# A change to a kernel

A Trainium2 kernel in Tile for eight cores. Each change is traced through the code before it is run; then its result is given, and at the end why.

## The inputs

From the reference program:

~~~python
D_MODEL = 1024
BATCH = 1
SEQ = 512
DEPTH = 2
RMS_EPS = 1e-5
SSD_EXPAND = 2
SSD_INNER = SSD_EXPAND * D_MODEL
SSD_HEAD_DIM = 64
SSD_HEADS = SSD_INNER // SSD_HEAD_DIM
SSD_STATE = 128
SSD_GROUPS = 4
SSD_HPG = SSD_HEADS // SSD_GROUPS
SSD_CONV = 4
SSD_CHUNK = 128
SSD_CONV_CH = SSD_INNER + 2 * SSD_GROUPS * SSD_STATE
ATTN_HEAD_DIM = 128
ATTN_KV_HEADS = D_MODEL // ATTN_HEAD_DIM
ATTN_PATTERNS = ((128, 1), (512, 4), (2048, 16))
ATTN_N_PAT = len(ATTN_PATTERNS)
ATTN_Q_HEADS = ATTN_N_PAT * ATTN_KV_HEADS
ATTN_OUT = ATTN_KV_HEADS * ATTN_HEAD_DIM
ATTN_BLOCK = 128
ROPE_THETA = 500000.0
ROPE_DIM = ATTN_HEAD_DIM // 4
FFN_HIDDEN = -(-8 * D_MODEL // (3 * 256)) * 256
_SEGMENTS = (SSD_INNER, SSD_CONV_CH, SSD_HEADS, ATTN_Q_HEADS * ATTN_HEAD_DIM,
             ATTN_OUT, ATTN_OUT, D_MODEL, D_MODEL)
IN_SPLITS = tuple(int(s) for s in np.cumsum(_SEGMENTS)[:-1])
N_IN = int(sum(_SEGMENTS))
kernel_name = "hybrid_ssd_dilated_attn_gated_block"
def setup_float32(seed: int = 0) -> dict:
    key = jax.random.key(0)
    ks = jax.random.split(key, 16)
    f32 = jnp.float32
    def dense(k, shape, fan_in):
        return jax.random.normal(k, shape, f32) * fan_in ** -0.5
    def gain(k, shape):
        return 1.0 + 0.02 * jax.random.normal(k, shape, f32)
    dt0 = jnp.exp(jax.random.uniform(ks[5], (DEPTH, SSD_HEADS), f32, math.log(1e-3), math.log(1e-1)))
    return {
        "x": jax.random.normal(ks[0], (BATCH, SEQ, D_MODEL), f32),
        "norm_mix": gain(ks[1], (DEPTH, D_MODEL)),
        "w_in": dense(ks[2], (DEPTH, D_MODEL, N_IN), D_MODEL),
        "conv_w": dense(ks[3], (DEPTH, SSD_CONV, SSD_CONV_CH), SSD_CONV),
        "conv_b": 0.02 * jax.random.normal(ks[4], (DEPTH, SSD_CONV_CH), f32),
        "dt_bias": dt0 + jnp.log(-jnp.expm1(-dt0)),
        "a_log": jnp.log(jax.random.uniform(ks[6], (DEPTH, SSD_HEADS), f32, 1.0, 16.0)),
        "d_skip": gain(ks[7], (DEPTH, SSD_HEADS)),
        "ssd_norm": gain(ks[8], (DEPTH, SSD_INNER)),
        "w_ssd_branch": dense(ks[9], (DEPTH, SSD_INNER, D_MODEL), SSD_INNER),
        "w_attn_branch": dense(ks[10], (DEPTH, ATTN_OUT, D_MODEL), ATTN_OUT),
        "w_out": dense(ks[11], (DEPTH, D_MODEL, D_MODEL), D_MODEL),
        "norm_ffn": gain(ks[12], (DEPTH, D_MODEL)),
        "w_gate_up": dense(ks[13], (DEPTH, D_MODEL, 2 * FFN_HIDDEN), D_MODEL),
        "w_down": dense(ks[14], (DEPTH, FFN_HIDDEN, D_MODEL), FFN_HIDDEN),
        "norm_final": gain(ks[15], (D_MODEL,)),
    }
def setup_float32(seed=0):
    import zlib
    import numpy as np
    out = dict(_drawn_inputs(seed))
    spreads = {}
    factors = {'d_skip': 6.041, 'ssd_norm': 3.761, 'norm_ffn': 2.96, 'norm_final': 2.858}
    for name, (base, spread) in spreads.items():
        noise = np.random.default_rng([zlib.crc32(name.encode()), seed]).standard_normal(out[name].shape)
        drawn = base * np.exp(spread * noise) if base else spread * noise
        out[name] = __import__('jax').numpy.asarray(drawn.astype(out[name].dtype))
    for name, factor in factors.items():
        out[name] = (out[name] * factor).astype(out[name].dtype)
    return out
def setup_inputs():
    return {k: jnp.asarray(v).astype(jnp.bfloat16) for k, v in setup_float32(0).items()}
~~~

## The kernel

This version passes the check below.

~~~python
import ml_dtypes
import numpy as np
import concourse.bass as bass
from concourse import mybir
A = mybir.AluOpType
F = mybir.ActivationFunctionType
X = mybir.AxisListType.X
BF = mybir.dt.bfloat16
F32 = mybir.dt.float32
I32 = mybir.dt.int32
D = 1024
S = 512
L = 2
T = 256
NH = S // T
EPS = 1e-5
FF = 2816
FC = FF // 8
FT = (128, 128, 96)
NEG = -1e30
ALL = (("core_a", "core_b", "hbm"),)
C8 = ("core_a", "core_b", "hbm")
def input_shard_spec():
    return {
        "dt_bias": (None, C8),
        "a_log": (None, C8),
        "d_skip": (None, C8),
        "ssd_norm": (None, C8),
        "w_ssd_branch": (None, None, C8),
        "w_attn_branch": (None, None, C8),
        "w_out": (None, None, C8),
        "norm_ffn": (None, C8),
        "w_down": (None, None, C8),
        "norm_final": (C8,),
    }
def _tables():
    i = np.arange(128)
    ident = np.eye(128, dtype=np.float32)
    upper = (i[:, None] <= i[None, :]).astype(np.float32)
    rot = np.zeros((128, 128), np.float32)
    for d in range(16):
        rot[d + 16, d] = 1.0
        rot[d, d + 16] = 1.0
    q = i[:, None]
    k = i[None, :]
    def bias(ok):
        return np.where(ok, 0.0, NEG).astype(np.float32)
    m1 = np.concatenate([bias(k >= q), bias(k <= q)], axis=1)
    def dil(n):
        same = (q - k) % n == 0
        return np.concatenate([bias(same)] * 3 + [bias(same & (k <= q))], axis=1)
    ones = np.ones((128, T), np.float32)
    bf = ml_dtypes.bfloat16
    cb = np.concatenate([ident, upper, rot, ones], axis=1).astype(bf)
    cm = np.concatenate([m1, dil(4), dil(16)], axis=1).astype(bf)
    cf = np.concatenate([ident, upper, np.ones((128, 128), np.float32)], axis=1)
    inv = 500000.0 ** (-np.arange(0, 32, 2, dtype=np.float32) / 32)
    ang = np.arange(S, dtype=np.float32)[:, None] * inv[None, :].astype(np.float32)
    cos, sin = np.cos(ang).T, np.sin(ang).T
    rope = np.stack([np.concatenate([cos, cos]), np.concatenate([-sin, sin])], axis=1)
    sel = np.zeros((8, 8), np.float32)
    for r in range(8):
        sel[r, r - r % 2] = sel[r, r - r % 2 + 1] = 1.0
    return cb, cm, cf, rope.astype(bf), sel
def kernel(tc, ins, outs):
    from contextlib import ExitStack
    with ExitStack() as es:
        es.enter_context(tc.nc.allow_low_precision(reason="bf16 activations"))
        _body(es, tc, ins, outs)
def _body(es, tc, ins, outs):
    nc = tc.nc
    V, SC, G, PE = nc.vector, nc.scalar, nc.gpsimd, nc.tensor
    GRP = [list(range(8))]
    pid = nc.partition_id()
    grp = pid // 2
    cp = es.enter_context(tc.sbuf_pool(name="const", bufs=1))
    wp = es.enter_context(tc.sbuf_pool(name="weights", bufs=2))
    lp = es.enter_context(tc.sbuf_pool(name="layer", bufs=2))
    ap = es.enter_context(tc.sbuf_pool(name="act", bufs=2))
    sp = es.enter_context(tc.sbuf_pool(name="small", bufs=4))
    pmm = es.enter_context(tc.psum_pool(name="pmm", bufs=3))
    pat = es.enter_context(tc.psum_pool(name="pat", bufs=1))
    pms = es.enter_context(tc.psum_pool(name="pms", bufs=2))
    cb_np, cm_np, cf_np, rope_np, sel_np = _tables()
    ready, last = {}, {}
    dma = [0.0]
    now = [0.0]
    live = {}
    SLOTS = {"mm": 3, "ms": 2, "sc": 1}
    busy = dict.fromkeys(("PE", "V", "SC", "G"), 0.0)
    def key(ap):
        return ap.tensor.name, ap.offset, tuple(ap.shape)
    def when(ap):
        k = key(ap)
        return ready.get(k, last.get(k[0], 0.0))
    def wrote(ap, t):
        k = key(ap)
        ready[k] = t
        last[k[0]] = max(last.get(k[0], 0.0), t)
    def is_ap(v):
        return hasattr(v, "tensor") and hasattr(v, "free_size")
    def elems(ap):
        n = 1
        for d in ap.shape[1:]:
            n *= d
        return n
    def dma_est(dst, run, t0=None):
        n = 1
        for d in dst.shape:
            n *= d
        begin = max(dma[0], now[0] + 1.5 if t0 is None else t0)
        dma[0] = begin + n * 2 / 360e3 * (2 if run < 256 else 1)
        k = dst.tensor.name
        last[k] = max(last.get(k, 0.0), dma[0] + 0.5)
    xr = ins["x"][0].rearrange("(t p) d -> p t d", p=128)
    xts = [ap.tile([128, 2, D], BF, name=f"xt{i}", tag=f"ya{i}", bufs=1) for i in range(2)]
    def load_x(t):
        dst = xts[t // 2][:, t % 2, :]
        dma_est(dst, 1024)
        nc.sync.dma_start(out=dst, in_=xr[:, t, :])
    warm = cp.tile([1, 1], F32, name="warm")
    V.memset(warm[:], 0.0)
    SC.activation(warm[:], warm[:], F.Exp)
    load_x(0)
    load_x(1)
    rown = ap.tile([8, 128], BF, name="rown", bufs=1)
    nc.scalar.dma_start(rown[:], ins["norm_mix"][0].rearrange("(a c) -> a c", c=128))
    cb = cp.tile([128, cb_np.shape[1]], BF, name="cb")
    nc.scalar.dma_start(cb[:], nc.inline_tensor(cb_np, name="cb_t")[:])
    ident, upper, rot = cb[:, 0:128], cb[:, 128:256], cb[:, 256:384]
    last[cb[:].tensor.name] = last[rown[:].tensor.name] = 4.2
    ones = cb[:, 384 : 384 + T]
    rows = ap.tile([10, 1024], BF, name="rows", tag="pr0", bufs=1)
    V.memset(rows[:], 0.0)
    cwv = ins["conv_w"][:, :, :].rearrange("l j n -> (l j) n")
    for q, (off, c) in enumerate(((pid * 256, 256), (grp * 128 + 2048, 128), (grp * 128 + 2560, 128))):
        o_ = (0, 256, 384)[q]
        nc.gpsimd.dma_start(rows[0:8, o_ : o_ + c], cwv[:, bass.ds(off, c)])
        nc.gpsimd.dma_start(rows[8:10, o_ : o_ + c], ins["conv_b"][:, bass.ds(off, c)])
    heads = cp.tile([128, 3, L, 4], F32, name="heads")
    for n, nm in enumerate(("dt_bias", "a_log", "d_skip")):
        nc.gpsimd.dma_start(
            heads[:, n, :, :],
            ins[nm][:, :].flatten().unsqueeze(0).to_broadcast([128, 8]).rearrange("p (l h) -> p l h", l=L),
        )
    nc.gpsimd.dma_start(rows[0:2, 512:768], ins["ssd_norm"][:, :])
    nc.gpsimd.dma_start(rows[0:2, 768:896], ins["norm_ffn"][:, :])
    nc.gpsimd.dma_start(rows[0:1, 896:1024], ins["norm_mix"][1:2, bass.ds(pid * 128, 128)])
    nc.gpsimd.dma_start(rows[1:2, 896:1024], ins["norm_final"][:].unsqueeze(0))
    rope = cp.tile([32, 2, S], BF, name="rope")
    sel = cp.tile([128, 8], F32, name="sel")
    nc.gpsimd.dma_start(
        out=sel[:], in_=nc.inline_tensor(sel_np, name="sel_t")[bass.ds(pid, 1), :].to_broadcast([128, 8])
    )
    last[rows[:].tensor.name] = last[sel[:].tensor.name] = 20.0
    last[heads[:].tensor.name] = 6.0
    cf = cp.tile([128, cf_np.shape[1]], F32, name="cf")
    cm = cp.tile([128, cm_np.shape[1]], BF, name="cm")
    xo = cp.tile([128, 4, 128], BF, name="xo")
    m1, m2, m3 = cm[:, 0:256], cm[:, 256:768], cm[:, 768:1280]
    identf, upperf, onesf = cf[:, 0:128], cf[:, 128:256], cf[:, 256:384]
    w_in = [ins["w_in"][l].rearrange("(k p) n -> p k n", p=128) for l in range(L)]
    W = [{}, {}]
    queue = []
    marks = {None}
    def use(l, name):
        while any(q[2] == (l, name) for q in queue):
            queue.pop(0)[1](None)
        return W[l][name]
    def start(l, name, shape, bufs, pieces, need=None):
        for n, (sl, src) in enumerate(pieces):
            def go(after, n=n, sl=sl, src=src):
                if n == 0:
                    W[l][name] = wp.tile(shape, BF, name="w_" + name, bufs=bufs)
                dst = sl(W[l][name])
                if after is not None:
                    V.tensor_copy(dst[(slice(0, 1),) + (0,) * (len(dst.shape) - 2) + (slice(0, 1),)], after)
                    busy["V"] += 0.07
                dma_est(dst, dst.shape[-1])
                nc.sync.dma_start(out=dst, in_=src)
            if l == 0:
                go(None)
            else:
                queue.append((need, go, (l, name)))
    def pump(after, n=1):
        for _ in range(n):
            if queue and queue[0][0] in marks:
                queue.pop(0)[1](after)
    def load_in(l, name, segs):
        pieces, o = [], 0
        for off, c in segs:
            pieces.append((lambda t, o=o, c=c: t[:, :, o : o + c], w_in[l][:, :, bass.ds(off, c)]))
            o += c
        start(l, name, [128, 8, o], 1, pieces, ("proj", 0, 1))
    def load_weights(l):
        load_in(l, "x", [(pid * 256 + 2048, 256)])
        load_in(l, "bc", [(grp * 128 + 4096, 128), (grp * 128 + 4608, 128)])
        load_in(l, "vdt", [(pid * 128 + 9248, 128), (pid * 4 + 5120, 4)])
        if l == 0:
            dma_est(cf[:], 384)
            nc.sync.dma_start(cf[:], nc.inline_tensor(cf_np, name="cf_t")[:])
            dma_est(rope[:], 512)
            nc.sync.dma_start(rope[:], nc.inline_tensor(rope_np, name="rope_t")[:])
        load_in(
            l, "qk",
            [(pid * 128 + 5152, 128), (pid * 128 + 6176, 128), (pid * 128 + 7200, 128), (pid * 128 + 8224, 128)],
        )
        if l == 0:
            dma_est(cm[:], 1280)
            nc.sync.dma_start(cm[:], nc.inline_tensor(cm_np, name="cm_t")[:])
            load_x(2)
            load_x(3)
        load_in(l, "z", [(pid * 256, 256)])
        load_in(l, "g", [(pid * 128 + 10272, 128), (pid * 128 + 11296, 128)])
        if l == 0:
            dma_est(xo[:], 128)
            nc.sync.dma_start(out=xo[:], in_=xr[:, :, bass.ds(pid * 128, 128)])
        for nm, key in (("att", "w_attn_branch"), ("o", "w_out")):
            src = ins[key][l].rearrange("(k p) n -> p k n", p=128)
            start(l, nm, [128, 8, 128], 2, [(lambda t: t[:], src)])
        src = ins["w_ssd_branch"][l].rearrange("(k p) n -> p k n", p=128)
        start(
            l, "ssd", [128, 16, 128], 2,
            [(lambda t, k=k: t[:, k : k + 8, :], src[:, k : k + 8, :]) for k in (0, 8)],
        )
        wgu = ins["w_gate_up"][l].rearrange("(k p) n -> p k n", p=128)
        start(
            l, "gu", [128, 8, 2, FC], 1,
            [(lambda t, g=g: t[:, :, g, :], wgu[:, :, bass.ds(pid * FC + g * FF, FC)]) for g in range(2)],
            ("ffn", 0, 1),
        )
        wd = ins["w_down"][l].rearrange("(r f) n -> f r n", r=8)
        start(
            l, "dn", [128, 8, 3, 128], 1,
            [
                (lambda t, i=i, c=c: t[:c, :, i, :], wd[i * 128 : i * 128 + c, :, :])
                for i, c in enumerate(FT)
            ],
            ("down", 0, 1),
        )
    load_weights(0)
    load_weights(1)
    par = cp.tile([128, 8, 10], F32, name="par")
    parn = cp.tile([128, 8], F32, name="parn")
    pn0 = pms.tile([128, 8], BF, name="ms")
    PE.transpose(pn0[:], rown[:], ident[:8, :8])
    V.tensor_copy(parn[:], pn0[:])
    def pc(i, r):
        return par[:, i, r : r + 1]
    def col(key, n=0):
        if key == "nm0":
            return parn[:, n : n + 1]
        if key == "nm":
            return pc(7, 0)
        if key == "fin":
            return pc(7, 1)
        return pc(4 + n, key[1]) if key[0] == "sn" else pc(6, key[1])
    half = cp.tile([128, 4, 10], F32, name="half")
    aneg = cp.tile([128, L, 4], F32, name="aneg")
    def do(eng, meth, *a, **k):
        aps = [v for v in list(a) + list(k.values()) if is_ap(v)]
        n = max(elems(v) for v in aps)
        wide = any(v.dtype == F32 and elems(v) > 16 for v in aps)
        ptr = sum(1 for v in aps[1:] if elems(v) == 1)
        if eng is PE:
            n = elems(a[0])
            f32 = any(v.dtype == F32 for v in aps[1:])
            name, cost, lat = "PE", n * 0.00051 * (4 if f32 else 1) + 0.002, 0.2
        elif eng is V:
            f = 1.04 if wide or meth in ("scalar_tensor_tensor", "tensor_reduce") else 0.55
            if meth == "tensor_scalar" and ptr:
                f = max(f, 0.75)
            name, cost, lat = "V", 0.068 + n * f * 0.001, 0.13
        elif eng is SC:
            name, cost, lat = "SC", 0.05 + n * 0.00084 + (0.093 if ptr else 0), 0.2
        else:
            name, cost, lat = "G", 0.07 + n * 0.002, 0.2
        outs_ = [a[0]] + ([k["accum_out"]] if "accum_out" in k else [])
        yield "op", name, max((when(v) for v in aps), default=0.0)
        t = now[0] + cost
        busy[name] = t
        for v in outs_:
            wrote(v, t + lat)
        r_ = getattr(eng, meth)(*a, **k)
        print('EST', getattr(r_,'ins',r_).name, name, round(now[0],3), round(cost,3), meth, a[0].tensor.name)
    def spare(tag):
        return sorted(live.setdefault(tag, [0.0] * SLOTS[tag]))
    def psum(pool, shape, dt, tag):
        yield "slot", tag
        free = spare(tag)
        t0 = free.pop(0)
        live[tag] = free
        t = pool.tile(shape, dt, name=tag)
        last[t[:].tensor.name] = t0
        return t
    def free(tag):
        live[tag].append(now[0] + 0.5)
    def allgather(dst, src, pat_, hf):
        yield "op", "G", when(src)
        n = 1
        for d in dst.shape:
            n *= d
        start = max(now[0] + 0.9, dma[0])
        end = start + n * 2 / 360e3
        dma[0] = end
        busy["G"] = now[0] + 0.15
        wrote(dst, end + 0.8)
        print('EST', 'AG', 'DMA', round(now[0],3), round(end+0.8-now[0],3), 'ag', dst.tensor.name)
        with tc.collective(replica_groups=GRP, shared_outs=[dst], sems=1, stream=hf) as cc:
            inc = cc.remote_dma_broadcast_einops(dst, src, remote_sem=cc.sems[0], repeat=pat_)
            cc.wait_inc(cc.sems[0], inc, acquire=[dst])
    def tmp(shape, dt, name, hf, bufs=1):
        return ap.tile(shape, dt, name=name, tag=f"{name}{hf}", bufs=bufs)
    def tiny(shape, name, hf, dt=F32):
        return sp.tile(shape, dt, name=name, tag=f"{name}{hf}", bufs=2)
    def params():
        prow = yield from psum(pmm, [128, 8, 16], BF, "mm")
        for i in range(8):
            yield from do(PE, "transpose", prow[:, i, 0:10], rows[:, i * 128 : (i + 1) * 128], ident[:10, :10])
        yield from do(V, "tensor_copy", par[:], prow[:, :, 0:10])
        free("mm")
        yield from do(V, "tensor_scalar", half[:], par[:, 0:4, :], 0.5, None, A.mult)
        yield from do(SC, "activation", aneg[:], heads[:, 1, :, :], F.Exp)
        yield from do(V, "tensor_scalar", aneg[:], aneg[:], -1.0, None, A.mult)
    def rsqrt(v, w, hf):
        y = tiny([128, w], "rs_y", hf)
        yield from do(V, "tensor_scalar", y[:].bitcast(I32), v.bitcast(I32), -0.5, float(0x5F3759DF), A.mult, A.add)
        for _ in range(2):
            t = tiny([128, w], "rs_t", hf)
            yield from do(V, "tensor_tensor", t[:], y[:], y[:], A.mult)
            yield from do(V, "scalar_tensor_tensor", t[:], t[:], -0.5, v, A.mult, A.mult)
            y2 = tiny([128, w], "rs_y", hf)
            yield from do(V, "scalar_tensor_tensor", y2[:], t[:], 1.5, y[:], A.add, A.mult)
            y = y2
        return y
    hT = cp.tile([128, S], F32, name="hT")
    U = {}
    LS = {}
    def own_x():
        po = yield from psum(pms, [128, S], BF, "ms")
        for b in range(4):
            yield from do(PE, "transpose", po[:, b * 128 : (b + 1) * 128], xo[:, b, :], ident)
        yield from do(V, "tensor_copy", hT[:], po[:])
        free("ms")
    def first_u(hf):
        u = tmp([128, 8, T], BF, "g8", hf, 3)
        ss = tiny([128, 2], "ss0", hf)
        junk = ap.tile([128, D], BF, name="junk", tag="pr1", bufs=1)
        for b in range(2):
            yield from do(SC, "activation", junk[:], xts[hf][:, b, :], F.Square, accum_out=ss[:, b : b + 1])
        yield from do(V, "tensor_scalar", ss[:], ss[:], 1.0 / D, EPS, A.mult, A.add)
        r = yield from rsqrt(ss[:], 2, hf)
        xn = tmp([128, 2, D], BF, "g8", hf, 3)
        for b in range(2):
            yield from do(V, "tensor_scalar", xn[:, b, :], xts[hf][:, b, :], r[:, b : b + 1], None, A.mult)
        for k in range(0, 8, 2):
            p = yield from psum(pmm, [128, 2, T], BF, "mm")
            for kk in range(2):
                for b in range(2):
                    yield from do(PE, "transpose",
                        p[:, kk, b * 128 : (b + 1) * 128], xn[:, b, (k + kk) * 128 : (k + kk + 1) * 128], ident
                    )
            yield from do(V, "tensor_scalar", u[:, k, :], p[:, 0, :], col("nm0", k), None, A.mult)
            yield from do(SC, "mul", u[:, k + 1, :], p[:, 1, :], col("nm0", k + 1))
            free("mm")
        U[0, hf] = (u, None)
    def layer_state(l):
        raw = lp.tile([128, 4, S + 3], BF, name="raw")
        qk = lp.tile([128, 4, S], BF, name="qk")
        vt = lp.tile([128, 4, 128], BF, name="vt")
        st = lp.tile([128, 256], F32, name="st")
        dg = lp.tile([128, 4, 5, 128], BF, name="dg")
        LS[l] = dict(raw=raw, qk=qk, vt=vt, st=st, dg=dg)
        yield from do(V, "memset", raw[:, :, 0:3], 0.0)
    def diags(l):
        dg = LS[l]["dg"]
        for i in range(4):
            for j in range(5):
                r = 8 + l if j == 4 else 4 * l + j
                yield from do(V, "tensor_scalar", dg[:, i, j, :], ident, half[:, i, r : r + 1], None, A.mult)
    def in_proj(l, hf, o):
        t0 = hf * T
        u, row = U[l, hf]
        if row is not None:
            rr = yield from row(BF)
            for k in range(8):
                yield from do(V, "tensor_tensor", u[:, k, :], u[:, k, :], rr[:], A.mult)
        me = (l, hf)
        def mm2(wt, c0, c1):
            p = yield from psum(pmm, [128, 2, T], F32, "mm")
            for i, c in enumerate((c0, c1)):
                for k in range(8):
                    yield from do(PE, "matmul", p[:, i, :], wt[:, k, c : c + 128], u[:, k, :], start=(k == 0), stop=(k == 7))
            return p
        xc = tmp([128, 4, T], BF, "xc", hf)
        o["xc"] = xc
        def conv(n, p):
            ls = LS[l]
            raw, dg = ls["raw"], ls["dg"]
            yield from do(SC, "copy", raw[:, 2 * n : 2 * n + 2, 3 + t0 : 3 + t0 + T], p[:])
            free("mm")
            yield "need", ("lstate", l)
            p = yield from psum(pmm, [128, 2, T], F32, "mm")
            for i in range(2):
                for j in range(4):
                    yield from do(PE, "matmul",
                        p[:, i, :], dg[:, 2 * n + i, j, :], raw[:, 2 * n + i, t0 + j : t0 + j + T],
                        start=(j == 0), stop=False,
                    )
                yield from do(PE, "matmul", p[:, i, :], dg[:, 2 * n + i, 4, :], ones, start=False, stop=True)
            th = tmp([128, 2, T], BF, f"th{n}", hf)
            yield from do(SC, "activation", th[:], p[:], F.Tanh)
            yield from do(V, "scalar_tensor_tensor", xc[:, 2 * n : 2 * n + 2, :], th[:], 1.0, p[:], A.add, A.mult)
            free("mm")
        def steps(pv):
            dtr = tiny([128, 2, 4], "dtr", hf)
            yield from do(V, "tensor_tensor",
                dtr[:], pv[:, :, 128:132], heads[:, 0, l, :].unsqueeze(1).to_broadcast([128, 2, 4]), A.add
            )
            yield from do(SC, "copy", LS[l]["vt"][:, 2 * hf : 2 * hf + 2, :], pv[:, :, 0:128])
            free("mm")
            f8 = [tiny([128, 8], f"sp{i}", hf) for i in range(5)]
            xv = dtr[:].rearrange("p b h -> p (b h)")
            yield from do(V, "scalar_tensor_tensor", f8[0][:], xv, -1.0, xv, A.mult, A.min)
            yield from do(SC, "activation", f8[1][:], f8[0][:], F.Exp)
            yield from do(V, "tensor_scalar", f8[2][:], f8[1][:], 2.0, None, A.add)
            yield from do(V, "reciprocal", f8[2][:], f8[2][:])
            yield from do(V, "tensor_tensor", f8[1][:], f8[1][:], f8[2][:], A.mult)
            yield from do(V, "tensor_tensor", f8[2][:], f8[1][:], f8[1][:], A.mult)
            yield from do(V, "tensor_scalar", f8[3][:], f8[2][:], 1.0 / 13, None, A.mult)
            for c in (11, 9, 7, 5, 3):
                yield from do(V, "scalar_tensor_tensor", f8[3][:], f8[3][:], 1.0 / c, f8[2][:], A.add, A.mult)
            yield from do(V, "scalar_tensor_tensor", f8[3][:], f8[3][:], 1.0, f8[1][:], A.add, A.mult)
            yield from do(V, "tensor_scalar", f8[4][:], xv, 0.0, None, A.max)
            dt = tiny([128, 2, 4], "dt", hf)
            yield from do(V, "scalar_tensor_tensor", dt[:].rearrange("p b h -> p (b h)"), f8[3][:], 2.0, f8[4][:], A.mult, A.add)
            adt = tiny([128, 2, 4], "adt", hf)
            yield from do(V, "tensor_tensor", adt[:], dt[:], aneg[:, l, :].unsqueeze(1).to_broadcast([128, 2, 4]), A.mult)
            ahl = tiny([128, 2, 2, 4], "ahl", hf, BF)
            yield from do(V, "tensor_copy", ahl[:, 0, :, :], adt[:])
            yield from do(V, "tensor_tensor", ahl[:, 1, :, :], adt[:], ahl[:, 0, :, :], A.subtract)
            o.update(dt=dt, adt=adt, ahl=ahl)
        def rotary(n, p):
            qk = LS[l]["qk"][:, 2 * n : 2 * n + 2, t0 : t0 + T]
            if n == 0:
                yield from do(SC, "copy", qk, p[:])
            else:
                yield from do(SC, "copy", qk[:, 0, :], p[:, 0, :])
                yield from do(SC, "mul", qk[:, 1, :], p[:, 1, :], 128.0**-0.5)
            free("mm")
            p = yield from psum(pmm, [128, 2, T], F32, "mm")
            for i in range(2):
                yield from do(PE, "matmul", p[:, i, :], rot, qk[:, i, :], start=True, stop=True)
            rt = tmp([32, 2, T], BF, "rt", hf)
            yield from do(V, "tensor_tensor",
                qk[0:32, :, :], qk[0:32, :, :],
                rope[:, 0, t0 : t0 + T].unsqueeze(1).to_broadcast([32, 2, T]), A.mult,
            )
            yield from do(V, "tensor_tensor",
                rt[:], p[0:32, :, :], rope[:, 1, t0 : t0 + T].unsqueeze(1).to_broadcast([32, 2, T]), A.mult
            )
            free("mm")
            yield from do(V, "tensor_tensor", qk[0:32, :, :], qk[0:32, :, :], rt[:], A.add)
        def gate_z(pz):
            th = tmp([128, 2, T], BF, "th0", hf)
            yield from do(SC, "activation", th[:], pz[:], F.Tanh, scale=0.5)
            zs = tmp([128, 2, T], BF, "zs", hf)
            yield from do(V, "scalar_tensor_tensor", zs[:], th[:], 1.0, pz[:], A.add, A.mult)
            free("mm")
            o["zs"] = zs
        def gates(p):
            gt = tmp([128, 2, T], BF, "gt", hf)
            yield from do(SC, "activation", gt[:], p[:], F.Tanh, scale=0.5)
            free("mm")
            o["gt"] = gt
        for n, nm in enumerate(("x", "bc")):
            p = yield from mm2(use(l, nm), 0, 128)
            yield "spawn", conv(n, p), ("conv", n, me), 0
        pv = yield from psum(pmm, [128, 2, 132], F32, "mm")
        for b in range(2):
            for k in range(8):
                yield from do(PE, "matmul",
                    pv[:, b, :], u[:, k, b * 128 : (b + 1) * 128], use(l, "vdt")[:, k, :], start=(k == 0), stop=(k == 7)
                )
        yield "spawn", steps(pv), ("dt", me), 0
        for n in range(2):
            p = yield from mm2(use(l, "qk"), 256 * n, 256 * n + 128)
            yield "spawn", rotary(n, p), ("rot", n, me), 1
        pz = yield from psum(pmm, [128, 2, T], F32, "mm")
        for b in range(2):
            for k in range(8):
                yield from do(PE, "matmul", pz[:, b, :], u[:, k, b * 128 : (b + 1) * 128], use(l, "z")[:, k, :], start=(k == 0), stop=(k == 7))
        yield "spawn", gate_z(pz), ("z", me), 0
        p = yield from mm2(use(l, "g"), 0, 128)
        yield "spawn", gates(p), ("g", me), 1
        yield "mark", ("proj", l, hf)
    def ssd(l, hf, o):
        me = (l, hf)
        yield "need", ("conv", 0, me)
        yield "need", ("conv", 1, me)
        ls, xc = LS[l], o["xc"]
        ss = tiny([128, 2], "ssg", hf)
        ys = []
        def bch(t):
            return t.unsqueeze(2).to_broadcast([128, 4, 64])
        for b in range(2):
            c = 2 * hf + b
            tk = slice(b * 128, (b + 1) * 128)
            pt = yield from psum(pms, [128, 3, 128], BF, "ms")
            for i in range(3):
                yield from do(PE, "transpose", pt[:, i, :], xc[:, i, tk], ident)
            xs = tmp([128, 3, 128], BF, "xs", hf)
            yield from do(SC, "copy", xs[:], pt[:])
            free("ms")
            xs4 = xs[:, 0:2, :].rearrange("p a c -> p (a c)").rearrange("p (h c) -> p h c", h=4)
            pc = yield from psum(pms, [128, 128], F32, "ms")
            yield from do(PE, "matmul", pc[:], xc[:, 2, tk], xc[:, 3, tk], start=True, stop=True)
            cbm = tmp([128, 128], BF, "cbm", hf)
            yield from do(V, "tensor_tensor", cbm[:], pc[:], upper, A.mult)
            free("ms")
            pump(cbm[0:1, 0:1])
            xd = tmp([128, 4, 64], BF, "xd", hf)
            yield from do(V, "tensor_tensor", xd[:], xs4, bch(heads[:, 2, l, :]), A.mult)
            yield "need", ("dt", me)
            dt, adt, ahl = o["dt"], o["adt"], o["ahl"]
            pa = yield from psum(pms, [128, 2, 4], F32, "ms")
            yield from do(PE, "matmul", pa[:, 0, :], upperf, adt[:, b, :], start=True, stop=True)
            yield from do(PE, "matmul", pa[:, 1, :], onesf, adt[:, b, :], start=True, stop=True)
            pb = yield from psum(pms, [128, 4, 128], F32, "ms")
            for h in range(4):
                for n in range(2):
                    yield from do(PE, "matmul",
                        pb[:, h, :], ahl[:, n, b, h : h + 1].to_broadcast([128, 128]), upper,
                        start=(n == 0), stop=(n == 1),
                    )
            ac = tiny([128, 3, 4], "ac", hf)
            yield from do(V, "tensor_copy", ac[:, 0:2, :], pa[:])
            free("ms")
            yield from do(V, "tensor_tensor", ac[:, 2, :], ac[:, 1, :], ac[:, 0, :], A.subtract)
            dm = tmp([128, 4, 128], F32, "dm", hf)
            for h in range(4):
                if h < 2:
                    yield from do(V, "tensor_scalar", dm[:, h, :], pb[:, h, :], ac[:, 0, h : h + 1], 0.0, A.subtract, A.min)
                else:
                    yield from do(SC, "activation", dm[:, h, :], pb[:, h, :], F.Relu, bias=ac[:, 0, h : h + 1], scale=-1.0)
            free("ms")
            ld = tmp([128, 4, 128], BF, "ld", hf)
            yield from do(SC, "activation", ld[:, 0:2, :], dm[:, 0:2, :], F.Exp)
            yield from do(SC, "activation", ld[:, 2:4, :], dm[:, 2:4, :], F.Exp, scale=-1.0)
            ea = tiny([128, 3, 4], "ea", hf)
            yield from do(SC, "activation", ea[:], ac[:], F.Exp)
            xdt = tmp([128, 4, 64], BF, "xdt", hf)
            yield from do(V, "tensor_tensor", xdt[:], xs4, bch(dt[:, b, :]), A.mult)
            m = tmp([128, 4, 128], BF, "m", hf)
            yield from do(V, "tensor_tensor", m[:], ld[:], cbm[:].unsqueeze(1).to_broadcast([128, 4, 128]), A.mult)
            py = yield from psum(pms, [128, 4, 64], F32, "ms")
            for h in range(4):
                yield from do(PE, "matmul", py[:, h, :], m[:, h, :], xdt[:, h, :], start=True, stop=True)
            if c < 3:
                xde = tmp([128, 4, 64], BF, "xde", hf)
                yield from do(V, "tensor_tensor", xde[:], xdt[:], bch(ea[:, 2, :]), A.mult)
            y = tmp([128, 4, 64], BF, "y", hf)
            yield from do(V, "tensor_tensor", y[:], xd[:], py[:], A.add)
            free("ms")
            st = ls["st"]
            if c > 0:
                yield "need", ("state", l, c - 1)
                pof = yield from psum(pms, [128, 4, 64], F32, "ms")
                yield from do(PE, "matmul", pof[:].rearrange("p h c -> p (h c)"), xc[:, 3, tk], ls["stb"][:], start=True, stop=True)
                yo = tmp([128, 4, 64], BF, "yo", hf)
                yield from do(V, "tensor_tensor", yo[:], pof[:], bch(ea[:, 0, :]), A.mult)
                free("ms")
                yield from do(V, "tensor_tensor", y[:], y[:], yo[:], A.add)
            if c < 3:
                pst = yield from psum(pms, [128, 256], F32, "ms")
                yield from do(PE, "matmul", pst[:], xs[:, 2, :], xde[:].rearrange("p h c -> p (h c)"), start=True, stop=True)
                stb = ap.tile([128, 256], BF, name="stb")
                if c == 0:
                    yield from do(V, "tensor_copy", st[:], pst[:])
                else:
                    s4 = st[:].rearrange("p (h c) -> p h c", h=4)
                    yield from do(V, "tensor_tensor", s4, s4, bch(ea[:, 1, :]), A.mult)
                    yield from do(V, "tensor_tensor", st[:], st[:], pst[:], A.add)
                free("ms")
                yield from do(SC, "copy", stb[:], st[:])
                ls["stb"] = stb
                yield "mark", ("state", l, c)
            yield "need", ("z", me)
            yz = tmp([128, 256], BF, "yz", hf, 2)
            yield from do(V, "tensor_tensor", yz[:], y[:].rearrange("p h c -> p (h c)"), o["zs"][:, b, :], A.mult)
            jk = tmp([128, 256], BF, "jk", hf)
            yield from do(SC, "activation", jk[:], yz[:], F.Square, scale=512.0**-0.5, accum_out=ss[:, b : b + 1])
            ys.append(yz)
        sg = tiny([128, 8, 2], "sg", hf)
        yield from allgather(sg[:], ss[:], "R p b -> S p R b", f"s{hf}")
        sm = tiny([128, 2, 8], "sm", hf)
        yield from do(V, "scalar_tensor_tensor",
            sm[:], sg[:].rearrange("p r b -> p b r"), 2 * EPS,
            sel[:].unsqueeze(1).to_broadcast([128, 2, 8]), A.add, A.mult,
        )
        tot = tiny([128, 2], "tot", hf)
        yield from do(V, "reduce_sum", tot[:], sm[:], axis=X)
        r = yield from rsqrt(tot[:], 2, hf)
        yn = tmp([128, 2, 256], BF, "yn", hf)
        for b in range(2):
            yield from do(V, "tensor_scalar", yn[:, b, :], ys[b][:], r[:, b : b + 1], None, A.mult)
        pt = yield from psum(pms, [128, 2, T], BF, "ms")
        for b in range(2):
            for a in range(2):
                yield from do(PE, "transpose", pt[:, a, b * 128 : (b + 1) * 128], yn[:, b, a * 128 : (a + 1) * 128], ident)
        yt = tmp([128, 2, T], BF, "yt", hf)
        yield from do(SC, "mul", yt[:, 0, :], pt[:, 0, :], col(("sn", l), 0))
        yield from do(V, "tensor_scalar", yt[:, 1, :], pt[:, 1, :], col(("sn", l), 1), None, A.mult)
        free("ms")
        ya = tmp([128, 8, 2, T], BF, "ya", hf)
        yield from allgather(ya[:], yt[:], "R p a t -> S p R a t", f"s{hf}")
        o["ya"] = ya
    def attention(l, hf, o):
        yield "need", ("dt", (l, hf))
        for h in range(hf + 1):
            yield "need", ("rot", 0, (l, h))
            yield "need", ("rot", 1, (l, h))
        ls = LS[l]
        at = tmp([128, T], BF, "at", hf)
        for b in range(2):
            j = 2 * hf + b
            n = (j + 1) * 128
            n1 = min(2, j + 1) * 128
            tq = slice(j * 128, (j + 1) * 128)
            sc = yield from psum(pat, [128, 1536], F32, "sc")
            base = 128 if j == 2 else (256 if j == 3 else 0)
            offs = {}
            pos = base
            order = (1, 2, 0) if j == 2 else (0, 1, 2)
            for g in order:
                nb = (n1 if g == 0 else n) // 128
                for i in range(nb):
                    kb = j + 1 - nb + i
                    offs[g, kb] = pos
                    pos += 128
            runs = []
            for g in order:
                for kb in sorted(k for (gg, k) in offs if gg == g):
                    o_ = offs[g, kb]
                    if runs and runs[-1][0] == g and o_ % 512 != 0:
                        runs[-1][3] += 1
                    else:
                        runs.append([g, kb, o_, 1])
            mk = (m1, m2, m3)
            for g, kb, o_, cnt in runs:
                w_ = cnt * 128
                dst = sc[:, o_ : o_ + w_]
                mo = (2 if g == 0 else 4) * 128 - (j + 1 - kb) * 128
                yield from do(PE, "matmul", dst, ls["qk"][:, g, tq], ls["qk"][:, 3, kb * 128 : kb * 128 + w_], start=True, stop=False)
                yield from do(PE, "matmul", dst, ident, mk[g][:, mo : mo + w_], start=False, stop=True)
            nm = tiny([128, 1], "nm", hf)
            yield from do(V, "tensor_reduce", nm[:], sc[:, base:pos], X, A.max, negate=True)
            pump(nm[0:1, 0:1])
            pr = ap.tile([128, 1536], BF, name="pr", tag=f"pr{hf}", bufs=1)
            rs = tiny([128, 1], "rs", hf)
            yield from do(SC, "activation", pr[:, base:pos], sc[:, base:pos], F.Exp, bias=nm[:], scale=1.0, accum_out=rs[:])
            free("sc")
            ri = tiny([128, 1], "ri", hf)
            yield from do(V, "reciprocal", ri[:], rs[:])
            dgn = tmp([128, 128], BF, "dgn", hf)
            yield from do(V, "tensor_scalar", dgn[:], ident, ri[:], None, A.mult)
            ptp = yield from psum(pms, [128, 4, 128], F32, "ms")
            for kb in range(j + 1):
                gs = [g for g in range(3) if (g, kb) in offs]
                for i, g in enumerate(gs):
                    yield from do(PE, "matmul",
                        ptp[:, kb, :], pr[:, offs[g, kb] : offs[g, kb] + 128], dgn[:],
                        start=(i == 0), stop=(i == len(gs) - 1),
                    )
            pT = tmp([128, 4, 128], BF, "pT", hf)
            yield from do(SC, "copy", pT[:, : j + 1, :], ptp[:, : j + 1, :])
            free("ms")
            po_ = yield from psum(pms, [128, 128], F32, "ms")
            for kb in range(j + 1):
                yield from do(PE, "matmul", po_[:], ls["vt"][:, kb, :], pT[:, kb, :], start=(kb == 0), stop=(kb == j))
            yield from do(SC, "copy", at[:, b * 128 : (b + 1) * 128], po_[:])
            free("ms")
        aa = tmp([128, 8, T], BF, "g8", hf, 3)
        yield from allgather(aa[:], at[:], "R p t -> S p R t", f"a{hf}")
        o["aa"] = aa
    def merge(l, hf, o):
        ya, aa = o["ya"], o["aa"]
        yield "until", when(aa[:])
        p = yield from psum(pmm, [128, 2, T], F32, "mm")
        for r in range(8):
            yield from do(PE, "matmul", p[:, 1, :], use(l, "att")[:, r, :], aa[:, r, :], start=(r == 0), stop=(r == 7))
        for r in range(16):
            yield from do(PE, "matmul", p[:, 0, :], use(l, "ssd")[:, r, :], ya[:, r // 2, r % 2, :], start=(r == 0), stop=(r == 15))
        mt = tmp([128, 2, T], BF, "ld", hf)
        yield from do(V, "scalar_tensor_tensor", mt[:], o["gt"][:], 1.0, p[:], A.add, A.mult)
        free("mm")
        pump(mt[0:1, 0, 0:1])
        mg = tmp([128, T], BF, "yo", hf)
        yield from do(V, "tensor_tensor", mg[:], mt[:, 0, :], mt[:, 1, :], A.add)
        ma = tmp([128, 8, T], BF, "g8", hf, 3)
        yield from allgather(ma[:], mg[:], "R p t -> S p R t", f"s{hf}")
        o["ma"] = ma
    def stats(hf, res):
        ht = hT[:, hf * T : (hf + 1) * T]
        sq = tmp([128, T], BF, "y", hf)
        yield from do(V, "tensor_tensor", sq[:], ht, ht, A.mult)
        pn = yield from psum(pms, [128, 2], F32, "ms")
        for b in range(2):
            yield from do(PE, "matmul", pn[:, b : b + 1], sq[:, b * 128 : (b + 1) * 128], ones[:, 0:1], start=True, stop=True)
        ps = tiny([128, 2], "psn", hf)
        yield from do(V, "tensor_scalar", ps[:], pn[:], 1.0 / D, EPS / 8, A.mult, A.add)
        free("ms")
        sg = tiny([128, 8, 2], "sg", hf)
        yield from allgather(sg[:], ps[:], "R p b -> S p R b", f"a{hf}")
        res["sg"] = sg
    def scale(hf, res):
        tot = tiny([128, 2], "tot", hf)
        yield from do(V, "reduce_sum", tot[:], res["sg"][:].rearrange("p r b -> p b r"), axis=X)
        return (yield from rsqrt(tot[:], 2, hf))
    def norm_gather(l, hf, p, wcol, key_, dt):
        ht = hT[:, hf * T : (hf + 1) * T]
        yield from do(V, "scalar_tensor_tensor", ht, p, 0.5, ht, A.mult, A.add)
        free("mm")
        pump(hT[0:1, hf * T : hf * T + 1])
        us = tmp([128, T], BF, "us", hf)
        yield from do(SC, "mul", us[:], ht, wcol)
        res = {}
        yield "spawn", stats(hf, res), ("stats", key_, l, hf), 0
        u = tmp([128, 8, T], BF, "g8", hf, 3)
        yield from allgather(u[:], us[:], "R p t -> S p R t", f"s{hf}")
        def row(dt):
            yield "need", ("stats", key_, l, hf)
            r = yield from scale(hf, res)
            pr = yield from psum(pms, [128, T], F32, "ms")
            for b in range(2):
                yield from do(PE, "matmul",
                    pr[:, b * 128 : (b + 1) * 128], r[:, b : b + 1].to_broadcast([128, 128]), identf,
                    start=True, stop=True,
                )
            rr = ap.tile([128, T], dt, name="rr", tag=f"rr{hf}", bufs=1)
            yield from do(SC, "copy", rr[:], pr[:])
            free("ms")
            return rr
        return u, row
    def w_out(l, hf, o):
        ma = o["ma"]
        yield "until", when(ma[:])
        p = yield from psum(pmm, [128, 2, T], F32, "mm")
        for r in range(8):
            yield from do(PE, "matmul", p[:, 0, :], use(l, "o")[:, r, :], ma[:, r, :], start=(r == 0), stop=(r == 7))
        o["uf"] = yield from norm_gather(l, hf, p[:, 0, :], col(("nf", l)), "f", F32)
    def ffn(l, hf, o):
        u, row = o["uf"]
        w = use(l, "gu")
        o["has"] = has = []
        def rstd():
            o["rr"] = yield from row(F32)
        def hidden(i, c, p):
            if i:
                yield "need", ("ha", i - 1, l, hf)
            yield "need", ("rr", l, hf)
            rr = o["rr"]
            gu = tmp([128, 2, T], BF, "m", hf)
            yield from do(V, "tensor_tensor", gu[:c], p[:c], rr[:c].unsqueeze(1).to_broadcast([c, 2, T]), A.mult)
            free("mm")
            pump(gu[0:1, 0, 0:1])
            th = tmp([128, T], BF, "xdt", hf)
            yield from do(SC, "activation", th[:c], gu[:c, 0, :], F.Tanh, scale=0.5)
            sg = tmp([128, T], BF, "xde", hf)
            yield from do(V, "tensor_tensor", sg[:c], gu[:c, 0, :], gu[:c, 1, :], A.mult)
            hd = tmp([128, T], BF, "hd", hf, 2)
            yield from do(V, "scalar_tensor_tensor", hd[:c], th[:c], 1.0, sg[:c], A.add, A.mult)
            ha = tmp([128, 8, T], BF, "g8", hf, 3)
            yield from allgather(ha[:c], hd[:c], "R p t -> S p R t", f"s{hf}")
            has.append(ha)
        yield "spawn", rstd(), ("rr", l, hf), 0
        yield "until", when(u[:])
        for i, c in enumerate(FT):
            p = yield from psum(pmm, [128, 2, T], F32, "mm")
            for g in range(2):
                for k in range(8):
                    yield from do(PE, "matmul",
                        p[:c, g, :], w[:, k, g, i * 128 : i * 128 + c], u[:, k, :], start=(k == 0), stop=(k == 7)
                    )
            yield "spawn", hidden(i, c, p), ("ha", i, l, hf), 0
        yield "mark", ("ffn", l, hf)
    def down(l, hf, o):
        has = o["has"]
        yield "need", ("ha", 1, l, hf)
        yield "until", when(has[1][: FT[1]])
        p = yield from psum(pmm, [128, 2, T], F32, "mm")
        for i, c in enumerate(FT):
            yield "need", ("ha", i, l, hf)
            for r in range(8):
                yield from do(PE, "matmul",
                    p[:, 0, :], use(l, "dn")[:c, r, i, :], has[i][:c, r, :],
                    start=(i == 0 and r == 0), stop=(i == 2 and r == 7),
                )
        yield "mark", ("down", l, hf)
        if l + 1 < L:
            U[l + 1, hf] = yield from norm_gather(l, hf, p[:, 0, :], col("nm"), "m", BF)
        else:
            yield from final(hf, p[:, 0, :])
    def final(hf, p):
        ht = hT[:, hf * T : (hf + 1) * T]
        yield from do(V, "scalar_tensor_tensor", ht, p, 0.5, ht, A.mult, A.add)
        free("mm")
        hw = ap.tile([128, T], F32, name="hw", tag=f"yn{hf}", bufs=1)
        yield from do(SC, "mul", hw[:], ht, col("fin"))
        res = {}
        yield "spawn", stats(hf, res), ("stats", "o", hf), 0
        pf = yield from psum(pms, [128, 2, 128], F32, "ms")
        for b in range(2):
            yield from do(PE, "transpose", pf[:, b, :], hw[:, b * 128 : (b + 1) * 128], identf)
        fo = tmp([128, 2, 128], BF, "us", hf)
        yield from do(SC, "copy", fo[:], pf[:])
        free("ms")
        fa = tmp([128, 2, 8, 128], BF, "g8", hf, 3)
        yield from allgather(fa[:], fo[:], "R p b c -> S p b R c", f"s{hf}")
        yield "need", ("stats", "o", hf)
        r = yield from scale(hf, res)
        ob = tmp([128, 2, D], BF, "g8", hf, 3)
        for b in range(2):
            src = fa[:, b, :, :].rearrange("p r c -> p (r c)")
            if b:
                yield from do(SC, "mul", ob[:, b, :], src, r[:, b : b + 1])
            else:
                yield from do(V, "tensor_scalar", ob[:, b, :], src, r[:, b : b + 1], None, A.mult)
            t = hf * T + b * 128
            nc.sync.dma_start(out=outs[0][0, t : t + 128, :], in_=ob[:, b, :])
    def layer(l, hf):
        o = {}
        if hf:
            yield "need", ("proj", l, 0)
        yield "rank", 3
        yield from in_proj(l, hf, o)
        yield "rank", 1
        yield "spawn", attention(l, hf, o), ("attn", l, hf), 1
        yield "spawn", ssd(l, hf, o), ("ssd", l, hf), 0
        yield "need", ("attn", l, hf)
        yield "need", ("ssd", l, hf)
        yield "need", ("g", (l, hf))
        yield "rank", 0
        yield from merge(l, hf, o)
        yield from w_out(l, hf, o)
        yield "rank", 1
        yield from ffn(l, hf, o)
        yield from down(l, hf, o)
    def stream(hf):
        if hf:
            yield "need", ("proj", 0, 0)
            yield from own_x()
        yield from first_u(hf)
        for l in range(L):
            yield from layer(l, hf)
    def setup(l):
        yield from layer_state(l)
        if l == 0:
            yield from params()
        else:
            yield "need", ("state", 0, 2)
        yield from diags(l)
    class Stream:
        def __init__(self, gen, rank, done=None):
            self.gen, self.rank, self.done, self.req, self.clock = gen, rank, done, None, 0.0
    def drive(streams):
        def advance(s):
            while True:
                try:
                    s.req = next(s.gen)
                except StopIteration:
                    streams.remove(s)
                    marks.add(s.done)
                    return
                kind = s.req[0]
                if kind == "spawn":
                    child = Stream(s.req[1], s.req[3], s.req[2])
                    child.clock = now[0]
                    streams.append(child)
                    advance(child)
                elif kind == "mark":
                    marks.add(s.req[1])
                elif kind == "rank":
                    s.rank = s.req[1]
                else:
                    return
        for s in list(streams):
            advance(s)
        while streams:
            moved = False
            for s in list(streams):
                if s in streams and s.req[0] == "need" and s.req[1] in marks:
                    advance(s)
                    moved = True
            if moved:
                continue
            slots = [s for s in streams if s.req[0] == "slot" and spare(s.req[1])]
            if slots:
                advance(min(slots, key=lambda s: (max(spare(s.req[1])[0] - now[0], 0.0), s.rank)))
                continue
            ops = [s for s in streams if s.req[0] in ("op", "until")]
            start = {id(s): max(busy[s.req[1]], s.req[2]) if s.req[0] == "op" else s.req[1] for s in ops}
            first = min(start.values())
            s = min((s for s in ops if start[id(s)] <= first + 0.05), key=lambda s: (s.rank, start[id(s)]))
            now[0] = start[id(s)]
            advance(s)
    eng = mybir.EngineType
    with tc.manual_schedule(engines={eng.PE, eng.DVE, eng.Activation}):
        drive([Stream(stream(0), 1), Stream(stream(1), 2), Stream(setup(0), 2, ("lstate", 0)), Stream(setup(1), 3, ("lstate", 1))])
~~~

## The check

Each version is built for the chip and then run in the instruction-level simulator with its race detector on. The run must end, and the outputs must be finite and agree with the reference within bounds. A version can fail by a data race, a semaphore race, a deadlock, NaN or inf, wrong values, a read of memory that it has not written, or a refusal by the build. The simulator fills memory that was never written with NaN and refuses most reads of bytes that still belong to an earlier tile. Tile gives a tile its slot at its first write; tiles of one tag take their slots in the order in which the code first writes them, while other ready work may be reordered; a deadlock over slots is found when the kernel is built.

## Change 1, to the kernel above

~~~diff
--- before.py
+++ after.py
@@ -88,6 +88,7 @@
     live = {}
     SLOTS = {"mm": 3, "ms": 2, "sc": 1}
     busy = dict.fromkeys(("PE", "V", "SC", "G"), 0.0)
+    born = {}
     def key(ap):
         return ap.tensor.name, ap.offset, tuple(ap.shape)
     def when(ap):
@@ -276,7 +277,8 @@
         else:
             name, cost, lat = "G", 0.07 + n * 0.002, 0.2
         outs_ = [a[0]] + ([k["accum_out"]] if "accum_out" in k else [])
-        yield "op", name, max((when(v) for v in aps), default=0.0)
+        reads = [when(v) for v in aps if not any(v is w for w in outs_)]
+        yield "op", name, max(reads + [born.get(a[0].tensor.name, 0.0)])
         t = now[0] + cost
         busy[name] = t
         for v in outs_:
@@ -291,7 +293,7 @@
         t0 = free.pop(0)
         live[tag] = free
         t = pool.tile(shape, dt, name=tag)
-        last[t[:].tensor.name] = t0
+        born[t[:].tensor.name] = t0
         return t
     def free(tag):
         live[tag].append(now[0] + 0.5)
~~~

### Trace

1. The diff, hunk by hunk.
 - Hunk 1 adds the Python dict `born`.
 - Hunk 2 changes the start estimate in `do`: outputs are dropped by identity (`v is w`), and `born.get(a[0].tensor.name, 0.0)` is added.
 - Hunk 3 stores a PSUM slot's estimated free time in `born` instead of `last`.
 - No tile, bank, tag, shape or semaphore is named differently. Only the order in which `drive` emits instructions can move.

2. Is the new Python legal? `a[0]` is an AP in every `do` call, and the list passed to `max` always has the born entry. A PSUM reader falls back to `last`, which `wrote` fills when the producer is emitted. This closes.

3. What moves? Before, an accumulating matmul saw its own output at `t + lat`, so each cost about 0.2 more. Now matmuls into one bank are estimated back to back. PSUM slot order still goes through `spare` and `free`, after the last reader is emitted, so that part holds. What remains is readers ordered against writers only by estimate, with no `"need"`.

4. Which cross-stream reads lack a `"need"`? `conv` reads `dg` after `yield "need", ("lstate", l)`, which closes `half` and `dg`. `parn` is written before `drive`. `par` rows used by `w_out` come after `ssd`, which needs `conv`, which needs `lstate`. `aneg` is different: `params` writes it (`activation", aneg[:]`, then the times −1), while `steps` reads `aneg[:, l, :]` for `adt`. No `"need"` stands before that read, and `("lstate", 0)` is not asked for in `steps`. An unwritten `aneg` gives `when` = 0.0, so it does not delay the read.

5. When is `aneg` written? `params` first emits eight transposes of `rows`, and `last[rows[:].tensor.name]` is set to 20.0. These start at 20.0 or later. The `par` copy follows at about 20.26, `half` after it on VectorE, and only then the `Exp` into `aneg`, near 20.5.

6. When is `adt` emitted now? By hand, hf = 0, l = 0:
 - x blocks 0 and 1 end at 2.96, ready 3.46. Two Squares of 1.00 give `ss` at 5.66; scaling and `rsqrt` reach about 7.26; two `xn` writes of 0.84 give 9.06.
 - Sixteen transposes of 0.067, limited by two circulating `mm` slots (`prow` holds the third), run from 9.06 to 10.57. The slot for `mm2` is free at 11.0.
 - "x": 16 × 0.1325, 11.0 to 13.12. "bc": to 15.24. `pv`: 16 × 0.069, to 16.35. Weights are estimated ready by 9.4, so they do not hold this up.
 - `steps`: `dtr` at 16.55, `f8[0]` 16.76, Exp 16.96, then about 0.2 per dependent VectorE operation: the five-term loop ends near 19.26, `f8[4]` at 19.34, `dt` at 19.54, `adt` at 19.75.

7. Does VectorE contention push `adt` past `aneg`? `rotary(0)` comes due here: its rope multiply may take VectorE from 19.41 to 19.76, which moves `adt` to 19.97. Its `rt` operation, about 0.6 long, may then run from 19.9 to 20.5. At 20.5 `adt` (rank 0) meets the `par` copy (rank 2), and `drive` takes the lower rank among starts within 0.05. `half` and the `Exp` come after that copy. In either case `adt` precedes the first write of `aneg`.

8. Old estimate for comparison: the extra 0.2 on 16 transposes and on 48 matmuls of x, bc and `pv` adds roughly 12, which put `adt` near 30, well behind `params`. The passing order rested on that slack alone.

9. Can Tile repair it? Dependencies follow trace order, and a tile gets its slot at its first write. A read traced before any write of `aneg` has no producer to wait on. The `adt` multiply thus takes bytes that nothing wrote under that name. How the builder words the refusal is not in the printed lines.

10. Remaining places, briefly. Tag `th0` is shared by `conv(0)` and `gate_z`; `conv` waits for `lstate`, which marks after the many `diags` operations, so `gate_z` could overtake it. With z estimated ready at 19.4, either order is only possible: `conv` allocates `th` after its own matmuls, and an overtaking `gate_z` would simply use the slot first. An interleaving of the two pairs could be a slot cycle, but it is not shown. `dt_bias` and `d_skip` in `heads` are loaded before `drive`.

11. Weighing: the unwritten read of `aneg` follows from the deterministic emission order and is met early in layer 0, while the slot cycle is merely possible. NaN in `adt` would be its consequence if it were let through. The forecast is a read of never-written memory.

Verdict before the run: it reads memory that it has not written, or goes out of bounds (chance of passing: 9 in 100).

### Result

The version read memory that it had not written, or went out of bounds.

~~~text
concourse.bass_interp.WorkerFailure: Worker process crashed during simulation: 1 (exit code 1), 2 (exit code 1), 3 (exit code 1), 4 (exit code 1), 5 (exit code 1), 6 (exit code 1), 7 (exit code 1), 8 (exit code 1)
Worker 1 raised RuntimeError: Attempt to read data for sbuf tensor aneg_202 (id: 32) accessed memory that's uninitialized
(The other workers' errors are in this exception's `raised`, and on stderr.)
~~~

## Trying a fix

Steps 4 to 9 found this fault. The uninitialized sbuf tensor `aneg_202` is the tile that `params` writes and the `adt` multiply in `steps` reads. A repair can write `aneg` before the `rows` work and mark it for `steps`; unmarked `hT`, `vt` and `raw` handoffs get the same guard.

~~~diff
--- before.py
+++ after.py
@@ -317,4 +317,7 @@
         return sp.tile(shape, dt, name=name, tag=f"{name}{hf}", bufs=2)
     def params():
+        yield from do(SC, "activation", aneg[:], heads[:, 1, :, :], F.Exp)
+        yield from do(V, "tensor_scalar", aneg[:], aneg[:], -1.0, None, A.mult)
+        yield "mark", "aneg"
         prow = yield from psum(pmm, [128, 8, 16], BF, "mm")
         for i in range(8):
@@ -323,6 +326,4 @@
         free("mm")
         yield from do(V, "tensor_scalar", half[:], par[:, 0:4, :], 0.5, None, A.mult)
-        yield from do(SC, "activation", aneg[:], heads[:, 1, :, :], F.Exp)
-        yield from do(V, "tensor_scalar", aneg[:], aneg[:], -1.0, None, A.mult)
     def rsqrt(v, w, hf):
         y = tiny([128, w], "rs_y", hf)
@@ -403,4 +404,6 @@
             free("mm")
             yield "need", ("lstate", l)
+            if hf:
+                yield "need", ("conv", n, (l, 0))
             p = yield from psum(pmm, [128, 2, T], F32, "mm")
             for i in range(2):
@@ -437,4 +440,5 @@
             dt = tiny([128, 2, 4], "dt", hf)
             yield from do(V, "scalar_tensor_tensor", dt[:].rearrange("p b h -> p (b h)"), f8[3][:], 2.0, f8[4][:], A.mult, A.add)
+            yield "need", "aneg"
             adt = tiny([128, 2, 4], "adt", hf)
             yield from do(V, "tensor_tensor", adt[:], dt[:], aneg[:, l, :].unsqueeze(1).to_broadcast([128, 2, 4]), A.mult)
@@ -465,5 +469,5 @@
             yield from do(V, "tensor_tensor", qk[0:32, :, :], qk[0:32, :, :], rt[:], A.add)
         def gate_z(pz):
-            th = tmp([128, 2, T], BF, "th0", hf)
+            th = tmp([128, 2, T], BF, "thz", hf)
             yield from do(SC, "activation", th[:], pz[:], F.Tanh, scale=0.5)
             zs = tmp([128, 2, T], BF, "zs", hf)
@@ -621,4 +625,5 @@
         yield "need", ("dt", (l, hf))
         for h in range(hf + 1):
+            yield "need", ("dt", (l, h))
             yield "need", ("rot", 0, (l, h))
             yield "need", ("rot", 1, (l, h))
@@ -747,4 +752,5 @@
     def w_out(l, hf, o):
         ma = o["ma"]
+        yield "need", "own"
         yield "until", when(ma[:])
         p = yield from psum(pmm, [128, 2, T], F32, "mm")
@@ -853,4 +859,5 @@
             yield "need", ("proj", 0, 0)
             yield from own_x()
+            yield "mark", "own"
         yield from first_u(hf)
         for l in range(L):
~~~

The `aneg` writes are now traced before the `rows` transposes, and `steps` cannot pass without their mark. The other needs sit where their stream holds no PSUM slot, and their marks come from streams that do not wait for it. The `thz` tag costs 1 KiB per half and removes the possible cycle on `th0`. The main risk is the shifted order: two `ssd` streams each holding `pa` while asking for `pb`, or another fault hidden by the first. Chance of passing: 77 in 100.

The patched version passed the check.

The run bears out the `aneg` mark and need: the patch cures the fault and keeps change 1 whole (not run on a chip). The guards for `hT`, `vt` and `raw` and the tag `thz` are not proven alone. Three guards order more than their reads need: `conv` of half 1 waits for all of half 0's `conv`, not just its copy into `raw`; `attention` of half 1 waits for all of half 0's `steps`, not just its copy into `vt`; and `w_out` waits for `own_x` before matmuls that do not read `hT`. Unmended: two `ssd` streams could each hold `pa` and wait for `pb`.

## Why change 1 failed

The rule, from the message and the printed `drive` code: a tile passed between streams running under `drive` needs an order in the code, such as a `"need"` on a mark set after its write or a spawn of the reader after it, because an unwritten tile yields 0.0 from `when` and its reader is not delayed. Before the change only the larger estimates kept this pair in order.

The code implies harm on a chip: `adt` would multiply by whatever bytes lay there. Not run.

The trace in hindsight. The forecast was right, by the real cause; steps 4 to 7 decided it.

Step 6 says the transposes run "from 9.06 to 10.57". The last group starts when its slot is free, near 10.39, and four transposes of 0.067 end near 10.66; the 11.0 for `mm2` is unaffected.

Step 9 speaks of "How the builder words the refusal". The build went through; the simulator stopped on the read.

Step 4 singles out `aneg`, but `norm_gather` of half 0 also reads `hT`, which `own_x` writes in the other stream with no mark. It also missed two handoffs from half 0 to half 1: `attention` reads `vt`, which half 0's `steps` writes, and `conv` reads the last columns of `raw` that half 0's `conv` writes. No run shows any of these pairs out of order. Step 10's doubt over `th0` was settled by the build, which went through with the shared tag: change 1's order holds no such slot cycle. The patched version moves `gate_z` to its own tag. Step 7's times for `rotary` are estimates, not run.

To carry over. When a change alters the time estimates that choose the emission order, list each tile written in one stream and read in another, and check that the code, by a `"need"` and `"mark"` or by a spawn after the write, and not the estimate, orders the pair.
